# Decoder layers with four attention branches and a gated feed-forward block

A Trainium2 kernel in Tile, and a series of changes to it. Each change is traced through the code, then its result is given.

The kernel runs `depth` layers over 512 tokens and a model width of 1024: a normalised mixing block with MoBA-style, forgetting, latent and dilated attention, an output projection, and a SiLU-gated feed-forward block. Each fp32 operand of a projection is split into a high and a low `F32R` part, and `mm3` adds three TensorE products per term in a PSUM bank. Weights arrive through `wraw` and are split by ScalarE and by VectorE or GpSimd into `whi` and `wlo`, or into a pair given by `into=`. `weave` interleaves attention units with projection steps so that TensorE has work during each softmax. Tile orders engines and DMAs by the tiles they touch, and tagged slots (`ring`, `temp`, `slot…`, the PSUM pools) limit how many tiles are live at once.

## The inputs

The reference program's inputs, by name, type and shape:

~~~text
x: float32 [1, 512, 1024]
positions: int32 [1, 512]
w_in: float32 [2, 1024, 2660]
b_forget: float32 [2, 4]
g_mla_q: float32 [2, 192]
w_mla_q_up: float32 [2, 192, 384]
g_mla_kv: float32 [2, 128]
w_mla_kv_up: float32 [2, 128, 512]
w_out: float32 [2, 1024, 1024]
g_pre_mix: float32 [2, 1024]
g_post_mix: float32 [2, 1024]
w_gate: float32 [2, 1024, 2816]
w_up: float32 [2, 1024, 2816]
w_down: float32 [2, 2816, 1024]
g_pre_ffn: float32 [2, 1024]
g_post_ffn: float32 [2, 1024]
~~~

## The kernel

This version passes the check below.

~~~python
import math
from contextlib import ExitStack
import numpy as np
import concourse.bass as bass
import concourse.tile as tile
from concourse import mybir
from concourse._compat import with_exitstack
F32 = mybir.dt.float32
F32R = mybir.dt.float32r
I32 = mybir.dt.int32
AF = mybir.ActivationFunctionType
ALU = mybir.AluOpType
PSUM = bass.MemoryType.PSUM
P = 128
S = 512
NR = 16
NTMP = 7
WRAW = 4
WSPL = 6
PRW = 896
PTW = 256
PTB = 2
PT3 = 1
AHEAD = 0
PE_MANUAL = False
START = ["Activation", "DVE", "Pool"]
PSHARE_MIX = 5
PSHARE_FFN = 100
HEAD_SPANS = [(0, 2), (2, 4)]
NT = S // P
D = 1024
KD = D // P
FF = 2816
KF = FF // P
EPS = 1e-6
NEG = -1e30
C_MOBA, C_FOX, C_LAT, C_DIL = 0, 768, 1536, 1892
N_LAT = 356
L_CQ, L_CKV, L_KR = 4, 196, 324
K_ID, K_TRI, K_CAUSAL, K_DIL, K_SGN, K_FQ, K_FR = 0, 128, 256, 768, 1280, 1281, 1282
K_ALL = K_FR + 16
def _constants():
    c = np.zeros((P, K_ALL), np.float32)
    p = np.arange(P)
    c[:, K_ID:K_ID + P] = np.eye(P)
    c[:, K_TRI:K_TRI + P] = p[:, None] <= p[None, :]
    d = p[:, None] - np.arange(S)[None, :] + (S - P)
    c[:, K_CAUSAL:K_CAUSAL + S] = np.where(d >= 0, 0.0, NEG)
    m = (d <= 128).astype(int) + (d % 4 == 0) + (d % 16 == 0)
    c[:, K_DIL:K_DIL + S] = np.where((d >= 0) & (m > 0), np.log(np.maximum(m, 1)), NEG)
    c[:, K_SGN] = np.where(p % 64 < 32, -1.0, 1.0)
    c[:, K_FQ] = (10000.0 ** (-(p % 32) / 32.0)).astype(np.float32)
    c[:, K_FR:K_FR + 16] = (10000.0 ** (-np.arange(16) / 16.0)).astype(np.float32)
    return c
def _two_pi_parts():
    parts, rest = [], 2.0 * math.pi
    for _ in range(3):
        e = math.floor(math.log2(rest)) - 7
        v = math.floor(rest / 2.0 ** e) * 2.0 ** e
        parts.append(v)
        rest -= v
    parts.append(float(np.float32(rest)))
    return parts
def f32(ap):
    return ap.bitcast(F32)
@with_exitstack
def decoder(ctx, tc, x, positions, w_in, b_forget, g_mla_q, w_mla_q_up, g_mla_kv, w_mla_kv_up,
            w_out, g_pre_mix, g_post_mix, w_gate, w_up, w_down, g_pre_ffn, g_post_ffn, consts, out):
    nc = tc.nc
    depth = w_in.shape[0]
    keep = ctx.enter_context(tc.tile_pool(name="keep", bufs=1))
    wp = ctx.enter_context(tc.tile_pool(name="wp", bufs=1))
    small = ctx.enter_context(tc.tile_pool(name="small", bufs=8))
    ps_mm = ctx.enter_context(tc.tile_pool(name="ps_mm", bufs=3, space=PSUM))
    ps_s = ctx.enter_context(tc.tile_pool(name="ps_s", bufs=2, space=PSUM))
    ps_t = ctx.enter_context(tc.tile_pool(name="ps_t", bufs=2, space=PSUM))
    ps_o = ctx.enter_context(tc.tile_pool(name="ps_o", bufs=1, space=PSUM))
    def bank(pool, name):
        return pool.tile([P, 512], F32, name=name, tag=pool.name)
    scratch = ctx.enter_context(tc.tile_pool(name="scratch", bufs=1, space=bass.MemoryType.DRAM))
    x_mid = [scratch.tile([S, D], F32, name=f"x_mid{l}") for l in range(depth - 1)]
    def R(dt, name):
        return keep.tile([P, 512], dt, name=name, tag="ring", bufs=NR)
    def T(dt, name):
        return keep.tile([P, 512], dt, name=name, tag="temp", bufs=NTMP)
    def slot(tag, dt, name):
        n = 6 if tag == "E" else 4
        return keep.tile([P, n, 512], dt, name=name, tag="slot" + tag)[:, 0:4, :]
    def load_x(l, t):
        xt = [R(F32, "xt") for _ in range(2)]
        src = x[0] if l == 0 else x_mid[l - 1]
        for c in range(2):
            nc.sync.dma_start(xt[c], src[t * P:(t + 1) * P, 512 * c:512 * c + 512])
        return xt
    cst = keep.tile([P, K_ALL], F32, name="cst")
    x0 = load_x(0, 0)
    nc.scalar.dma_start(cst[:, K_ID:K_TRI], consts[:, K_ID:K_TRI])
    ident = cst[:, K_ID:K_ID + P]
    tri = cst[:, K_TRI:K_TRI + P]
    ones = keep.tile([P, P], F32, name="ones")
    nc.vector.memset(ones, 1.0)
    warm = small.tile([P, 1], F32, name="warm", tag="warm", bufs=1)
    nc.scalar.activation(warm, ones[:, 0:1], AF.Square)
    mhalf = keep.tile([P, 2], F32, name="mhalf")
    nc.vector.memset(mhalf, -0.5)
    cosT = keep.tile([P, S], F32, name="cosT")
    sinT = keep.tile([P, S], F32, name="sinT")
    cosN = keep.tile([P, NT, 16], F32, name="cosN")
    sinN = keep.tile([P, NT, 16], F32, name="sinN")
    pt3h = [keep.tile([P, 256], F32R, name=f"pt3h{i}") for i in range(PT3)]
    pt3l = [keep.tile([P, 256], F32R, name=f"pt3l{i}") for i in range(PT3)]
    for z in pt3h + pt3l:
        nc.vector.memset(f32(z[:, 0:P]), 0.0)
    def gain(src, l, queue=nc.scalar):
        g = [R(F32, "gain") for _ in range(2)]
        for c in range(2):
            queue.dma_start(g[c], src[l:l + 1, 512 * c:512 * c + 512].broadcast_to([P, 512]))
        return g
    chunk_no = [0]
    pool_share = [PSHARE_MIX]
    def weights(src, shape, parts=P, into=None):
        raw = wp.tile([P] + shape, F32, name="wraw", tag="wraw", bufs=WRAW)
        if into is None:
            hi = wp.tile([P] + shape, F32R, name="whi", tag="whi", bufs=WSPL)
            lo = wp.tile([P] + shape, F32R, name="wlo", tag="wlo", bufs=WSPL)
        else:
            hi, lo = into
        nc.sync.dma_start(raw[:parts], src)
        nc.scalar.copy(hi[:parts], raw[:parts])
        chunk_no[0] += 1
        if chunk_no[0] % pool_share[0] == 0:
            nc.gpsimd.tensor_tensor(lo[:parts], raw[:parts], f32(hi[:parts]), op=ALU.subtract)
        else:
            nc.vector.tensor_tensor(lo[:parts], raw[:parts], f32(hi[:parts]), op=ALU.subtract)
        return hi, lo
    def w_cols(l, c0, n, k0, kn):
        return w_in[l, k0 * P:(k0 + kn) * P, c0:c0 + n].rearrange("(k p) c -> p k c", p=P)
    def weights_v(l, c0, i):
        return weights(w_cols(l, c0, 256, 2 * i, 2), [2, 256])
    def mm3(ps, a_hi, a_lo, b_hi, b_lo, start, stop):
        nc.tensor.matmul(ps, a_hi, b_hi, start=start, stop=False)
        nc.tensor.matmul(ps, a_hi, b_lo, start=False, stop=False)
        nc.tensor.matmul(ps, a_lo, b_hi, start=False, stop=stop)
    def rstd(ss, n, w=1):
        r = small.tile([P, w], F32, name="rstd", tag="rstd")
        nc.vector.tensor_scalar(r, ss, 1.0 / n, EPS, op0=ALU.mult, op1=ALU.add)
        nc.gpsimd.tensor_tensor(r, r, mhalf[:, 0:w], op=ALU.pow)
        return r
    def pre_norm(t, xt, g, h):
        hn, r = norm_stats(xt)
        return norm_turn(t, norm_apply(xt, g, hn, r), h)
    def norm_stats(xt):
        ss = small.tile([P, 2], F32, name="ss", tag="ss")
        hn = [T(F32, "hn") for _ in range(2)]
        for j in range(2):
            nc.scalar.activation(hn[j], xt[j], AF.Square, accum_out=ss[:, j:j + 1])
        return hn, post_norm_prep(ss)
    def norm_apply(xt, g, hn, r):
        pts = []
        for j in range(2):
            nc.vector.scalar_tensor_tensor(hn[j], xt[j], r, g[j], op0=ALU.mult, op1=ALU.mult)
            pt = bank(ps_t, "hnT")
            for k in range(4):
                nc.tensor.transpose(pt[:, k * P:(k + 1) * P], hn[j][:, k * P:(k + 1) * P], ident)
            pts.append(pt)
        return pts
    def norm_turn(t, pts, h):
        for j in range(2):
            v = pts[j].rearrange("p (k t) -> p k t", k=4)
            hi, lo = [h[i][j][:, :, t * P:(t + 1) * P] for i in range(2)]
            last = nc.scalar.copy(hi, v), nc.vector.tensor_tensor(lo, v, f32(hi), op=ALU.subtract)
        return last
    def post_norm_prep(ss, r_of=D):
        tot = small.tile([P, 1], F32, name="sst", tag="sst")
        nc.vector.tensor_tensor(tot, ss[:, 0:1], ss[:, 1:2], op=ALU.add)
        return rstd(tot, r_of)
    def rope_tables():
        pos = T(F32, "pos")
        posn = small.tile([P, NT], F32, name="posn", tag="posn", bufs=1)
        posi = T(I32, "posi")
        posni = small.tile([P, NT], I32, name="posni", tag="posni", bufs=1)
        nc.scalar.dma_start(posi, positions[0:1, :].broadcast_to([P, S]))
        nc.scalar.dma_start(posni, positions.rearrange("o (t p) -> p (o t)", p=P))
        nc.vector.tensor_copy(pos, posi)
        nc.vector.tensor_copy(posn, posni)
        nc.vector.tensor_scalar(pos, pos, cst[:, K_FQ:K_FQ + 1], None, op0=ALU.mult)
        angn = small.tile([P, NT * 16], F32, name="angn", tag="angn", bufs=1)
        for t in range(NT):
            nc.vector.tensor_scalar(angn[:, 16 * t:16 * (t + 1)], cst[:, K_FR:K_FR + 16], posn[:, t:t + 1], None, op0=ALU.mult)
        kn = small.tile([P, NT * 16], F32, name="kn", tag="kn", bufs=1)
        magic = 1.5 * 2.0 ** 23
        pi = 3.1415925
        for ang, k, ct, st in ((angn, kn, cosN.rearrange("p t j -> p (t j)"), sinN.rearrange("p t j -> p (t j)")),
                               (pos, f32(posi), cosT, sinT)):
            nc.vector.tensor_scalar(k, ang, 1.0 / (2.0 * math.pi), magic, op0=ALU.mult, op1=ALU.add)
            nc.vector.tensor_scalar(k, k, magic, None, op0=ALU.subtract)
            for c in _two_pi_parts():
                nc.vector.scalar_tensor_tensor(ang, k, -c, ang, op0=ALU.mult, op1=ALU.add)
            nc.vector.tensor_scalar(ang, ang, pi, -pi, op0=ALU.min, op1=ALU.max)
            nc.vector.tensor_scalar(k, ang, -1.0, None, op0=ALU.mult)
            nc.vector.tensor_tensor(k, k, ang, op=ALU.max)
            nc.vector.tensor_scalar(k, k, -1.0, math.pi / 2.0, op0=ALU.mult, op1=ALU.add)
            nc.scalar.activation(ct, k, AF.Sin)
            nc.scalar.activation(st, ang, AF.Sin)
        nc.vector.tensor_scalar(sinT, sinT, cst[:, K_SGN:K_SGN + 1], None, op0=ALU.mult)
    def mixing(l, h_in, in_slots, out_slots, w_first):
        def hh(k, ts=slice(0, S)):
            return h_in[0][k // 4][:, k % 4, ts]
        def hl(k, ts=slice(0, S)):
            return h_in[1][k // 4][:, k % 4, ts]
        mix = {}
        def proj_v(c0, tag):
            w = []
            vt = new_v(tag)
            def fetch():
                w.extend(w_first if w_first and c0 == C_FOX + 512 else [weights_v(l, c0, i) for i in range(4)])
            def step(t):
                ps = bank(ps_mm, "ps_v")
                ts = slice(t * P, (t + 1) * P)
                for k in range(KD):
                    hi, lo = w[k // 2]
                    mm3(ps[:, 0:256], hh(k, ts), hl(k, ts), hi[:, k % 2, :], lo[:, k % 2, :], k == 0, k == KD - 1)
                    yield 0.33
                put_v(vt, t, ps[:, 0:256].rearrange("p (a b d) -> p a b d", a=2, b=2))
            return vt, [(None if t else fetch, lambda t=t: step(t), 2.6) for t in range(NT)]
        def new_v(tag):
            return slot(tag, F32R, "v").rearrange("p t (c d) -> p t c d", d=64)
        def put_v(vt, t, src):
            v = vt[:, t].rearrange("p (a c) d -> p a c d", a=2)
            hi, lo = v[:, :, 0:4:3, :], v[:, :, 1:3, :]
            nc.scalar.copy(hi, src)
            nc.vector.tensor_tensor(lo, src, f32(hi), op=ALU.subtract)
        def fetch_T(c0):
            return [weights(w_cols(l, c0, P, 4 * i, 4), [4, P]) for i in range(2)]
        def proj_T(w):
            ps = bank(ps_mm, "ps_qk")
            for i in range(2):
                hi, lo = w[i]
                for j in range(4):
                    k = 4 * i + j
                    mm3(ps, hi[:, j, :], lo[:, j, :], hh(k), hl(k), k == 0, k == KD - 1)
                    yield 0.65
            return ps
        def rope(ps, scale):
            a = T(F32, "rope_a")
            b = T(F32, "rope_b")
            nc.scalar.mul(a, ps, scale)
            for i in range(4):
                o = i ^ 1
                nc.scalar.dma_start(b[32 * o:32 * o + 32, :], a[32 * i:32 * i + 32, :])
            nc.vector.tensor_tensor(a, a, cosT, op=ALU.mult)
            nc.gpsimd.tensor_tensor(b, b, sinT, op=ALU.mult)
            nc.vector.tensor_tensor(a, a, b, op=ALU.add)
            return a
        def q_pair(src, scale):
            r = []
            for i in range(2):
                q = R(F32R, "q_stk")
                own, oth = slice(64 * i, 64 * i + 64), slice(64 - 64 * i, 128 - 64 * i)
                nc.scalar.mul(q[own], src[own], scale)
                nc.vector.scalar_tensor_tensor(q[oth], src[own], scale, f32(q[own]), op0=ALU.mult, op1=ALU.subtract)
                r.append(q)
            return r
        def k_pair(src):
            r = []
            kl = R(F32R, "kl_stk")
            for i in range(2):
                kh = R(F32R, "kh_stk")
                own, oth = slice(64 * i, 64 * i + 64), slice(64 - 64 * i, 128 - 64 * i)
                nc.scalar.copy(kh[own], src[own])
                nc.scalar.copy(kh[oth], src[own])
                nc.vector.tensor_tensor(kl[own], src[own], f32(kh[own]), op=ALU.subtract)
                r.append((kh, kl[own]))
            return r
        def proj_qk(c0, rotary):
            passes = {}
            q = {}
            w = {}
            def fetch(j):
                w[j] = fetch_T(c0 + P * (2 * (j % 2) + j // 2))
            def step_q(i):
                ps = yield from proj_T(w[2 * i])
                q[i] = q_pair(rope(ps, 0.125), 1.0) if rotary else q_pair(ps, 0.125)
            def step_k(i):
                ps = yield from proj_T(w[2 * i + 1])
                for j, (kh, kl) in enumerate(k_pair(rope(ps, 1.0) if rotary else ps)):
                    passes[2 * i + j] = [(q[i][j], kh), (q[i][j][64 * j:64 * j + 64], kl)]
            return passes, [(lambda j=j: fetch(j), lambda j=j: (step_k if j % 2 else step_q)(j // 2), 5.2) for j in range(4)]
        units_done = [0]
        half_mix = {}
        park = {}
        def attention(e0, tag, passes, vt, bias, spans, outer):
            units = [(h, sp) for sp in spans for h in range(4)] if outer else [(h, sp) for h in range(4) for sp in spans]
            return [(attend(e0, tag, h, sp[0], sp[1], passes, vt, bias), sum(sp) * (sp[1] - sp[0]) + sp[1], lambda h=h: h in passes)
                    for h, sp in units]
        def run(steps):
            for fetch, go, _ in steps:
                if fetch:
                    fetch()
                for _ in go():
                    pass
        def weave(parts):
            steps = [st for _, fill in parts for st in fill]
            pending = [st[0] for st in steps]
            def stream():
                for i, (_, go, _) in enumerate(steps):
                    upto = next((j for j in range(i + 1, len(steps)) if steps[j][0]), i) if AHEAD else i
                    for j in range(upto + 1):
                        if pending[j]:
                            pending[j]()
                            pending[j] = None
                    yield from go()
            work = stream()
            owed = [0.0]
            def spend(cost):
                owed[0] += cost
                while owed[0] > 0:
                    got = next(work, None)
                    if got is None:
                        owed[0] = 0.0
                        return
                    owed[0] -= got
            plan = []
            for units, fill in parts:
                rate = sum(f[2] for f in fill) / sum(u[1] for u in units)
                plan += [(gen, rate * weight, ready) for gen, weight, ready in units]
            def begin(i):
                while not plan[i][2]():
                    owed[0] -= next(work)
                next(plan[i][0])
            guard = tc.manual_schedule(engines={mybir.EngineType.PE}) if PE_MANUAL else ExitStack()
            with guard:
                begin(0)
                for i, (gen, cost, _) in enumerate(plan):
                    if i + 1 < len(plan):
                        begin(i + 1)
                    for _ in gen:
                        spend(cost / 3)
                spend(1e9)
        def attend(e0, tag, h, qa, qb, passes, vt, bias):
            neg = small.tile([P, NT], F32, name="neg", tag="neg", bufs=3)
            den = small.tile([P, NT], F32, name="den", tag="den", bufs=3)
            inv = small.tile([P, NT], F32, name="inv", tag="inv", bufs=3)
            pr = keep.tile([P, PRW], F32, name="pr", tag="pr", bufs=2)
            offs = {}
            off = 0
            for qt in range(qa, qb):
                nk = (qt + 1) * P
                ps = bank(ps_s, "ps_s")
                w = max(256, nk)
                n = len(passes[h])
                for i, (a, b) in enumerate(passes[h]):
                    nc.tensor.matmul(ps[:, 0:w], a[:, qt * P:(qt + 1) * P], b[:, 0:w], start=i == 0, stop=i == n - 1)
                p = pr[:, off:off + nk]
                nc.vector.tensor_tensor_reduce(p, ps[:, 0:nk], bias(h, qt, p), scale=-1.0, scalar=3e38,
                                               op0=ALU.add, op1=ALU.min, accum_out=neg[:, qt:qt + 1])
                nc.scalar.activation(p, p, AF.Exp, bias=neg[:, qt:qt + 1], scale=-1.0, accum_out=den[:, qt:qt + 1])
                nc.vector.reciprocal(inv[:, qt:qt + 1], den[:, qt:qt + 1])
                nc.vector.tensor_scalar(p, p, inv[:, qt:qt + 1], None, op0=ALU.mult)
                offs[qt] = off
                off += nk
            yield
            ncol = (qb - qa) * P
            po = bank(ps_o, "ps_o")
            ops = {}
            def turn(kt):
                q0 = max(kt, qa)
                n = (qb - q0) * P
                pt = bank(ps_t, "pT")
                for qt in range(q0, qb):
                    nc.tensor.transpose(pt[:, (qt - q0) * P:(qt - q0 + 1) * P], pr[:, offs[qt] + kt * P:offs[qt] + (kt + 1) * P], ident)
                if n > P:
                    th = keep.tile([P, PTW], F32R, name="pth", tag="pth", bufs=PTB)
                    tl = keep.tile([P, PTW], F32R, name="ptl", tag="ptl", bufs=PTB)
                    wh, wl = th[:, 0:n], tl[:, 0:n]
                    ops[kt] = (wh, wl, po[:, (q0 - qa) * P:ncol])
                else:
                    i = units_done[0] % PT3
                    units_done[0] += 1
                    wh, wl = pt3h[i][:, P:], pt3l[i][:, P:]
                    ops[kt] = (pt3h[i], pt3l[i], po[:, ncol - 256:ncol])
                nc.scalar.copy(wh, pt[:, 0:n])
                nc.vector.tensor_tensor(wl, pt[:, 0:n], f32(wh), op=ALU.subtract)
            def weigh(kt):
                mh, ml, o = ops[kt]
                v = vt[:, kt, 2 * h:2 * h + 2, :].rearrange("p a d -> p (a d)")
                nc.tensor.matmul(o, v, mh, start=kt == 0, stop=False)
                nc.tensor.matmul(o, v, ml, start=False, stop=kt == qb - 1)
            turn(0)
            turn(1)
            yield
            weigh(0)
            if qb > 2:
                turn(2)
            yield
            weigh(1)
            if qb > 2:
                turn(3)
            yield
            for kt in range(2, qb):
                weigh(kt)
            e = e0 + h // 2
            cols = slice(qa * P, qb * P)
            own, oth = slice(64 * (h % 2), 64 * (h % 2) + 64), slice(64 - 64 * (h % 2), 128 - 64 * (h % 2))
            if h % 2 == 0:
                half_mix[e, qa] = (T(F32, "mixf"), T(F32, "mixt"))
            mf, mt = half_mix[e, qa]
            nc.scalar.copy(mt[own, 0:ncol], po[oth, 0:ncol])
            nc.vector.tensor_tensor(mf[own, 0:ncol], po[own, 0:ncol], mt[own, 0:ncol], op=ALU.add)
            if h % 2 == 1:
                if e0 not in mix:
                    m = slot(tag, F32R, "mix")
                    for i in range(2):
                        mix[e0 + i] = (m[:, 2 * i, :], m[:, 2 * i + 1, :])
                mh, ml = mix[e]
                nc.scalar.copy(mh[:, cols], mf[:, 0:ncol])
                nc.gpsimd.tensor_tensor(ml[:, cols], mf[:, 0:ncol], f32(mh[:, cols]), op=ALU.subtract)
        def window(col):
            return lambda h, qt, tmp: cst[:, col + (NT - 1 - qt) * P:col + S]
        vt_fox, steps = proj_v(C_FOX + 512, out_slots[0])
        run(steps)
        lat = slot(out_slots[3], F32, "lat")
        lat = [lat[:, t, :] for t in range(NT)]
        acc = [bank(ps_mm, "ps_lat") for _ in range(3)] + [bank(ps_o, "ps_lat")]
        for k in range(KD):
            hi, lo = weights(w_in[l, k * P:(k + 1) * P, C_LAT:C_LAT + N_LAT], [N_LAT])
            for t in range(NT):
                ts = slice(t * P, (t + 1) * P)
                mm3(acc[t][:, 0:N_LAT], hh(k, ts), hl(k, ts), hi, lo, k == 0, k == KD - 1)
        for t in range(NT):
            nc.scalar.copy(lat[t][:, 0:N_LAT], acc[t][:, 0:N_LAT])
        if l == 0:
            with tc.issue_after(normed[0].ins):
                nc.scalar.dma_start(cst[:, K_TRI:], consts[:, K_TRI:])
        bf = small.tile([P, 4], F32, name="bf", tag="bf", bufs=1)
        nc.gpsimd.dma_start(bf, b_forget[l:l + 1, :].broadcast_to([P, 4]))
        fg = small.tile([P, NT, 4], F32, name="fg", tag="fg", bufs=1)
        ab = small.tile([P, NT, 4], F32, name="ab", tag="fab", bufs=1)
        ex = small.tile([P, NT, 4], F32, name="ex", tag="fex", bufs=1)
        up = small.tile([P, NT, 4], F32, name="up", tag="fup", bufs=1)
        for t in range(NT):
            nc.vector.tensor_tensor(fg[:, t, :], lat[t][:, 0:4], bf, op=ALU.add)
        nc.vector.tensor_scalar(ab, fg, -1.0, None, op0=ALU.mult)
        nc.vector.tensor_tensor(ab, ab, fg, op=ALU.min)
        nc.scalar.activation(ex, ab, AF.Exp)
        nc.vector.tensor_scalar(up, ex, 1.0, None, op0=ALU.add)
        nc.vector.tensor_scalar(ab, up, -1.0, None, op0=ALU.add)
        nc.vector.tensor_tensor(ex, ex, ab, op=ALU.subtract)
        nc.scalar.activation(ab, up, AF.Ln)
        nc.vector.reciprocal(up, up)
        nc.vector.tensor_tensor(ex, ex, up, op=ALU.mult)
        nc.vector.tensor_tensor(ab, ab, ex, op=ALU.add)
        nc.vector.tensor_scalar(fg, fg, 0.0, None, op0=ALU.min)
        nc.vector.tensor_tensor(fg, fg, ab, op=ALU.subtract)
        psc = bank(ps_s, "ps_cum")
        for t in range(NT):
            for u in range(t + 1):
                nc.tensor.matmul(psc[:, 4 * t:4 * t + 4], ones if u < t else tri, fg[:, u, :], start=u == 0, stop=u == t)
        cum = small.tile([P, NT, 4], F32, name="cum", tag="cum", bufs=1)
        ncum = small.tile([P, NT, 4], F32, name="ncum", tag="ncum", bufs=1)
        pv = psc[:, 0:16].rearrange("p (t h) -> p t h", h=4)
        nc.vector.tensor_copy(cum, pv)
        nc.vector.tensor_scalar(ncum, pv, -1.0, None, op0=ALU.mult)
        ncb = {}
        def fox_bias(h, qt, tmp):
            if h not in ncb:
                ps = bank(ps_s, "ps_ncb")
                for t in range(NT):
                    nc.tensor.matmul(ps[:, t * P:(t + 1) * P], ncum[:, t, h:h + 1].to_broadcast([P, P]), ident, start=True, stop=True)
                ncb[h] = T(F32, "ncb")
                nc.scalar.copy(ncb[h], ps)
            nk = (qt + 1) * P
            nc.vector.scalar_tensor_tensor(tmp, ncb[h][:, 0:nk], cum[:, qt, h:h + 1], window(K_CAUSAL)(h, qt, tmp),
                                           op0=ALU.add, op1=ALU.add)
            return tmp
        fox_passes, fox_qk = proj_qk(C_FOX, False)
        if l == 0:
            with tc.issue_after(normed[0].ins), tc.issue_after(normed[1].ins):
                rope_tables()
        gq = keep.tile([P, 192], F32, name="gq", tag="gq", bufs=1)
        gkv = keep.tile([P, P], F32, name="gkv", tag="gkv", bufs=1)
        nc.gpsimd.dma_start(gq, g_mla_q[l:l + 1, :].broadcast_to([P, 192]))
        nc.gpsimd.dma_start(gkv, g_mla_kv[l:l + 1, :].broadcast_to([P, P]))
        jk = T(F32, "jk")
        pq0, pq1 = bank(ps_t, "cq0T"), bank(ps_t, "cq1T")
        pkv = bank(ps_s, "ckvT")
        for t in range(NT):
            ss = small.tile([P, 2], F32, name="ss2", tag="ss2")
            zq, zkv = lat[t][:, L_CQ:L_CKV], lat[t][:, L_CKV:L_KR]
            nc.scalar.activation(jk[:, 0:192], zq, AF.Square, accum_out=ss[:, 0:1])
            nc.scalar.activation(jk[:, 192:320], zkv, AF.Square, accum_out=ss[:, 1:2])
            r = small.tile([P, 2], F32, name="r2", tag="r2")
            nc.vector.tensor_scalar(r[:, 0:1], ss[:, 0:1], 1.0 / 192, EPS, op0=ALU.mult, op1=ALU.add)
            nc.vector.tensor_scalar(r[:, 1:2], ss[:, 1:2], 1.0 / 128, EPS, op0=ALU.mult, op1=ALU.add)
            nc.gpsimd.tensor_tensor(r, r, mhalf, op=ALU.pow)
            nc.vector.scalar_tensor_tensor(zq, zq, r[:, 0:1], gq, op0=ALU.mult, op1=ALU.mult)
            nc.vector.scalar_tensor_tensor(zkv, zkv, r[:, 1:2], gkv, op0=ALU.mult, op1=ALU.mult)
            ts = slice(t * P, (t + 1) * P)
            nc.tensor.transpose(pq0[:, ts], lat[t][:, L_CQ:L_CQ + P], ident)
            nc.tensor.transpose(pq1[0:64, ts], lat[t][:, L_CQ + P:L_CKV], ident)
            nc.tensor.transpose(pkv[:, ts], zkv, ident)
        def split(src, rows=P):
            hi, lo = R(F32R, "sp_hi"), R(F32R, "sp_lo")
            nc.scalar.copy(hi[0:rows], src)
            nc.vector.tensor_tensor(lo[0:rows], src, f32(hi[0:rows]), op=ALU.subtract)
            return hi[0:rows], lo[0:rows]
        q0, q1, kvT = split(pq0), split(pq1[0:64], 64), split(pkv)
        run(fox_qk[:1])
        wq0 = weights(w_mla_q_up[l, 0:P, :], [384])
        wq1 = weights(w_mla_q_up[l, P:192, :], [384], 64)
        wkv = weights(w_mla_kv_up[l], [512])
        nat = keep.tile([P, 8, 4, 96], F32, name="nat", tag="slotE")
        qn = [nat[:, t] for t in range(NT)]
        kn = [nat[:, NT + t] for t in range(NT)]
        vt_mla = new_v(out_slots[1])
        def rope_nat(x1, x2, c, s, o1, o2, t1):
            nc.vector.tensor_tensor(o1, x1, c, op=ALU.mult)
            nc.vector.tensor_tensor(t1, x2, s, op=ALU.mult)
            nc.vector.tensor_tensor(o1, o1, t1, op=ALU.subtract)
            nc.vector.tensor_tensor(o2, x2, c, op=ALU.mult)
            nc.vector.tensor_tensor(t1, x1, s, op=ALU.mult)
            nc.vector.tensor_tensor(o2, o2, t1, op=ALU.add)
        for t in range(NT):
            ts = slice(t * P, (t + 1) * P)
            ps = bank(ps_mm, "ps_qup")
            mm3(ps[:, 0:384], q0[0][:, ts], q0[1][:, ts], wq0[0], wq0[1], True, False)
            mm3(ps[:, 0:384], q1[0][:, ts], q1[1][:, ts], wq1[0][0:64], wq1[1][0:64], False, True)
            qr = small.tile([P, 4, 32], F32, name="qr", tag="qr", bufs=2)
            t1 = small.tile([P, 4, 16], F32, name="t1", tag="t1", bufs=2)
            pv = ps[:, 0:384].rearrange("p (h d) -> p h d", h=4)
            nc.scalar.mul(qn[t][:, :, 0:64], pv[:, :, 0:64], 96.0 ** -0.5)
            nc.scalar.mul(qr, pv[:, :, 64:96], 96.0 ** -0.5)
            rope_nat(qr[:, :, 0:16], qr[:, :, 16:32], cosN[:, t, None, :].to_broadcast([P, 4, 16]),
                     sinN[:, t, None, :].to_broadcast([P, 4, 16]), qn[t][:, :, 64:80], qn[t][:, :, 80:96], t1)
            ps = bank(ps_mm, "ps_kvup")
            mm3(ps, kvT[0][:, ts], kvT[1][:, ts], wkv[0], wkv[1], True, True)
            kv = ps.rearrange("p (h c d) -> p h c d", h=4, c=2)
            nc.scalar.copy(kn[t][:, :, 0:64], kv[:, :, 0, :])
            put_v(vt_mla, t, ps.rearrange("p (a b c d) -> p a b c d", a=2, b=2, c=2)[:, :, :, 1, :])
            rk = small.tile([P, 32], F32, name="rk", tag="rk", bufs=2)
            rope_nat(lat[t][:, L_KR:L_KR + 16], lat[t][:, L_KR + 16:L_KR + 32], cosN[:, t, :], sinN[:, t, :],
                     rk[:, 0:16], rk[:, 16:32], t1[:, 0, :])
            nc.vector.tensor_copy(kn[t][:, :, 64:96], rk[:, None, :].to_broadcast([P, 4, 32]))
        run(fox_qk[1:2])
        mla_passes = {}
        def mla_head(h):
            qk = []
            for src in (qn, kn):
                pt = bank(ps_t, "natT")
                for t in range(NT):
                    nc.tensor.transpose(pt[0:96, t * P:(t + 1) * P], src[t][:, h, :], ident)
                qk.append(split(pt[0:96], 96))
            (qh, ql), (kh, kl) = qk
            mla_passes[h] = [(qh, kh), (ql, kh), (qh, kl)]
            yield 0.9
        heads = [(None, lambda h=h: mla_head(h), 0.9) for h in range(4)]
        vt_moba, v_moba = proj_v(C_MOBA + 512, out_slots[2])
        moba_passes, moba_qk = proj_qk(C_MOBA, True)
        dil_passes, dil_qk = proj_qk(C_DIL, True)
        run(heads[:1])
        vt_dil, v_dil = proj_v(C_DIL + 512, "E")
        causal = window(K_CAUSAL)
        early, late = [2, 3, 4, 5, 0, 1], [6, 7]
        wo = {}
        xt = []
        gains = []
        h2 = []
        park = {}
        def fetch_early(c):
            for e in early:
                wo[e, c] = weights(w_out[l, e * P:(e + 1) * P, 512 * c:512 * c + 512], [512])
        def fetch_late(c):
            q = slot(in_slots[1 + 2 * c], F32R, "wlate")
            for i, e in enumerate(late):
                wo[e, c] = weights(w_out[l, e * P:(e + 1) * P, 512 * c:512 * c + 512], [512],
                                   into=(q[:, 2 * i, :], q[:, 2 * i + 1, :]))
        def project(t, c, es):
            ts = slice(t * P, (t + 1) * P)
            ps = bank(ps_mm, "ps_out")
            for i, e in enumerate(es):
                mm3(ps, mix[e][0][:, ts], mix[e][1][:, ts], *wo[e, c], i == 0, i == len(es) - 1)
                yield 0.65
            return ps
        def parked(t, c):
            if c == 0:
                if not park:
                    park["q"] = slot(in_slots[2], F32, "park")
                park[t, c] = park["q"][:, t, :]
            else:
                park[t, c] = keep.tile([P, PRW], F32, name="park", tag="pr", bufs=2)[:, 0:512]
            return park[t, c]
        def step_first(t, c, es):
            ps = yield from project(t, c, es)
            nc.scalar.copy(parked(t, c), ps)
        def close(t, ys):
            ss = small.tile([P, 2], F32, name="ssp", tag="ssp")
            for c in range(2):
                jk = T(F32, "jk2")
                nc.scalar.activation(jk, ys[c], AF.Square, accum_out=ss[:, c:c + 1])
                nc.vector.tensor_tensor(park[t, c], ys[c], gains[0][c], op=ALU.mult)
            r = post_norm_prep(ss)
            for c in range(2):
                nc.vector.scalar_tensor_tensor(xt[t][c], park[t, c], r, xt[t][c], op0=ALU.mult, op1=ALU.add)
            pre_norm(t, xt[t], gains[1], h2)
        def prepare():
            gains.extend([gain(g_post_mix, l), gain(g_pre_ffn, l)])
            xt.extend(load_x(l, t) for t in range(NT))
            h2.extend(new_h(out_slots))
            fetch_early(1)
        def step_last(t):
            ps = yield from project(t, 1, early + late)
            parked(t, 1)
            close(t, [park[t, 0], ps])
        def step_close(t):
            for c in range(2):
                ps = yield from project(t, c, late)
                nc.vector.tensor_tensor(park[t, c], ps, park[t, c], op=ALU.add)
            close(t, [park[t, 0], park[t, 1]])
        def fetch_first():
            fetch_early(0)
            fetch_late(0)
            fetch_late(1)
        fox = attention(2, "M0", fox_passes, vt_fox, fox_bias, HEAD_SPANS, False)
        mla = attention(4, "M1", mla_passes, vt_mla, causal, HEAD_SPANS, False)
        moba = attention(0, "M2", moba_passes, vt_moba, causal, HEAD_SPANS, False)
        dil = attention(6, in_slots[0], dil_passes, vt_dil, window(K_DIL), [(0, 2), (2, 4)], True)
        weave([(fox, fox_qk[2:] + v_moba + heads[1:]),
               (mla, v_dil + moba_qk[:2]),
               (moba, moba_qk[2:] + dil_qk),
               (dil[0:4], [(fetch_first, lambda: step_first(2, 0, early), 3.9), (None, lambda: step_first(3, 0, early), 3.9)]),
               (dil[4:8], [(None, lambda: step_first(0, 0, early + late), 5.2), (None, lambda: step_first(1, 0, early + late), 5.2),
                           (prepare, lambda: step_last(0), 5.2), (None, lambda: step_last(1), 5.2)])])
        run([(None, lambda t=t: step_first(t, 1, early), 0) for t in (2, 3)])
        run([(None, lambda t=t: step_close(t), 0) for t in (2, 3)])
        return xt, h2
    def ffn(l, xt, h, f_slots, after):
        fq = []
        for tag in f_slots + ["M0", "M1"]:
            q = slot(tag, F32, "f")
            fq += [q[:, i, :] for i in range(4)]
        def w_of(src, j):
            cs = slice(j * P, (j + 1) * P)
            return [weights(src[l, 4 * i * P:4 * (i + 1) * P, cs].rearrange("(k p) c -> p k c", p=P), [4, P]) for i in range(2)]
        def block(ps, w, hs):
            for k in range(KD):
                hi, lo = w[k // 4]
                mm3(ps[:, hs], hi[:, k % 4, :], lo[:, k % 4, :], h[0][k // 4][:, k % 4, hs], h[1][k // 4][:, k % 4, hs],
                    k == 0, k == KD - 1)
        for j in range(KF):
            if j == 0:
                wg, wu, wg1 = w_of(w_gate, 0), w_of(w_up, 0), w_of(w_gate, 1)
                pg, pu, pg1 = bank(ps_mm, "ps_g"), bank(ps_mm, "ps_u"), bank(ps_mm, "ps_g")
                for hs in (slice(0, 256), slice(256, 512)):
                    for ps, w in ((pg, wg), (pu, wu), (pg1, wg1)):
                        block(ps, w, hs)
            else:
                if j == 1:
                    pg = pg1
                else:
                    wg, pg = w_of(w_gate, j), bank(ps_mm, "ps_g")
                    block(pg, wg, slice(0, 512))
                wu, pu = w_of(w_up, j), bank(ps_mm, "ps_u")
                block(pu, wu, slice(0, 512))
            f = fq[j]
            nc.scalar.activation(f, pg, AF.Silu)
            nc.vector.tensor_tensor(f, f, pu, op=ALU.mult)
        tail = 3
        gpost = gain(g_post_ffn, l)
        acc = [[bank(p, "ps_d") for p in ps] for ps in ((ps_t, ps_t), (ps_s, ps_s), (ps_mm, ps_mm), (ps_mm, ps_o))]
        def load(j):
            fh, fl = T(F32R, "fh"), T(F32R, "fl")
            nc.scalar.copy(fh, fq[j])
            nc.vector.tensor_tensor(fl, fq[j], f32(fh), op=ALU.subtract)
            return fh, fl, [weights(w_down[l, j * P:(j + 1) * P, 512 * c:512 * c + 512], [512]) for c in range(2)]
        def step(t, j, fh, fl, w, cs=(0, 1)):
            ts = slice(t * P, (t + 1) * P)
            for c in cs:
                mm3(acc[t][c], fh[:, ts], fl[:, ts], w[c][0], w[c][1], j == 0, j == KF - 1)
        for j in range(KF - tail):
            ops = load(j)
            for t in range(NT):
                step(t, j, *ops)
        ops = [load(j) for j in range(KF - tail, KF)]
        for t in range(NT):
            for c in range(2):
                for i in range(tail):
                    step(t, KF - tail + i, *ops[i], cs=(c,))
            y = [R(F32, "y") for _ in range(2)]
            ss = small.tile([P, 2], F32, name="ssp", tag="ssp")
            for c in range(2):
                jk = T(F32, "jk3")
                nc.scalar.activation(jk, acc[t][c], AF.Square, accum_out=ss[:, c:c + 1])
                nc.vector.tensor_tensor(y[c], acc[t][c], gpost[c], op=ALU.mult)
            r = post_norm_prep(ss)
            for c in range(2):
                nc.vector.scalar_tensor_tensor(xt[t][c], y[c], r, xt[t][c], op0=ALU.mult, op1=ALU.add)
            after(t)
    def new_h(slots):
        tiles = [slot(s, F32R, "h") for s in slots]
        return (tiles[0:2], tiles[2:4])
    set_a, set_b = ["0", "1", "2", "3"], ["4", "5", "6", "7"]
    g = gain(g_pre_mix, 0, nc.sync)
    h = new_h(set_a)
    xt = {0: x0}
    w_first = []
    with tc.manual_schedule(engines={getattr(mybir.EngineType, e) for e in START}):
        st, tr = {0: norm_stats(x0)}, {}
        for t in range(NT):
            w_first.append(weights_v(0, C_FOX + 512, t))
            if t + 1 < NT:
                xt[t + 1] = load_x(0, t + 1)
                st[t + 1] = norm_stats(xt[t + 1])
            normed = norm_turn(t, norm_apply(xt[t], g, *st[t]), h)
    for l in range(depth):
        pool_share[0] = PSHARE_MIX
        xt, h = mixing(l, h, set_a, set_b, w_first if l == 0 else None)
        nxt = []
        def after(t):
            dst = out[0] if l + 1 == depth else x_mid[l]
            for c in range(2):
                nc.sync.dma_start(dst[t * P:(t + 1) * P, 512 * c:512 * c + 512], xt[t][c])
            if l + 1 < depth:
                if not nxt:
                    nxt.append(gain(g_pre_mix, l + 1))
                    nxt.append(new_h(set_b))
                pre_norm(t, xt[t], nxt[0], nxt[1])
        pool_share[0] = PSHARE_FFN
        ffn(l, xt, h, set_a, after)
        if nxt:
            h = nxt[1]
        set_a, set_b = set_b, set_a
_INS = ["x", "positions", "w_in", "b_forget", "g_mla_q", "w_mla_q_up", "g_mla_kv", "w_mla_kv_up", "w_out",
        "g_pre_mix", "g_post_mix", "w_gate", "w_up", "w_down", "g_pre_ffn", "g_post_ffn"]
def kernel(**inputs):
    import concourse.bacc as bacc
    from concourse.bass_utils import run_bass_kernel_spmd
    nc = bacc.Bacc("TRN2", target_bir_lowering=False, num_devices=1)
    arrays, args = {}, []
    named = [(n, np.ascontiguousarray(inputs[n])) for n in _INS] + [("consts", _constants())]
    for name, a in named:
        arrays[f"in_{name}_dram"] = a
        args.append(nc.dram_tensor(f"in_{name}_dram", a.shape, mybir.dt.from_np(a.dtype), kind="ExternalInput").ap())
    o = nc.dram_tensor("out_0_dram", (1, S, D), F32, kind="ExternalOutput").ap()
    with tile.TileContext(nc) as tc:
        decoder(tc, *args, o)
    r = run_bass_kernel_spmd(nc, [arrays], core_ids=[0])
    return r.results[0]["out_0_dram"]
~~~

## The check

Each version is built for the chip and then run in the instruction-level simulator with its race detector on. The run must end, and the outputs must be finite and agree with the reference within bounds. A version can fail by a data race (a PSUM bank conflict among them), a semaphore race, a deadlock, NaN or inf, wrong values, a read of memory that it has not written, or a refusal by the build. The simulator fills memory that was never written with NaN and refuses most reads of bytes that still belong to an earlier tile. Tile gives a tile its slot at its first write; tiles of one tag take their slots in the order in which the code first writes them, while other ready work may be reordered; a deadlock over slots is found when the kernel is built.

## Change 1, to the kernel above

~~~diff
--- before.py
+++ after.py
@@ -14,15 +14,19 @@
 P = 128
 S = 512
 NR = 16
-NTMP = 7
+NTMP = 6
+NHALF = 4
 WRAW = 4
 WSPL = 6
 PRW = 896
 PTW = 256
 PTB = 2
 PT3 = 1
+QAT = 0
+KAT = 0
 AHEAD = 0
 PE_MANUAL = False
+STARTORDER = "s0 a0 w0 t0 w1 w2 w3 s1 a1 s2 t1 a2 s3 t2 a3 t3"
 START = ["Activation", "DVE", "Pool"]
 PSHARE_MIX = 5
 PSHARE_FFN = 100
~~~

This change lowers `NTMP` from 7 to 6, so the `temp` tag has six slots, and adds the constants `NHALF`, `QAT`, `KAT` and `STARTORDER`. Two things are to be checked: whether six `temp` slots serve the `ncb`, `mixf`, `mixt` and rope tiles live together in `weave`, and whether `jk3` in `ffn` can get a slot when the three tail `fh`/`fl` pairs hold six.

`T` hands out `[P, 512]` tiles of tag `temp` with `bufs=NTMP`, now six; no line reads the four new constants. In `weave` an even head of fox, mla or moba writes one `mixf`/`mixt` pair per span, and the next odd head reads both pairs, so four tiles are live. Fox adds `ncb[h]`, last read in the `bias` of that head's second span, ahead of the first write of `ncb[h + 1]`: five. Rope tiles come only from `moba_qk` and `dil_qk`, woven with heads that have no `ncb`: four plus `rope_a` and `rope_b` is six. The dil units keep one pair live beside `jk2` and two `hn`.

In the tail of `ffn`, three `fh`/`fl` pairs fill all six slots until the matmuls of `t == 3` have read them, so `jk3` of `t == 0` waits. Those matmuls write `acc` banks held since `j == 0` and read six `whi` and six `wlo`, which `WSPL` covers. They read nothing made from `jk3`, so they run as ready work, the pairs are released, and `jk3` gets its slot.

Verdict: it passes the check.

Result: the version passed the check.

## Change 2, to the kernel above

~~~diff
--- before.py
+++ after.py
@@ -23,6 +23,7 @@
 PT3 = 1
 AHEAD = 0
 PE_MANUAL = False
+STARTORDER = "s0 a0 w0 t0 w1 w2 w3 s1 a1 s2 t1 a2 s3 t2 a3 t3"
 START = ["Activation", "DVE", "Pool"]
 PSHARE_MIX = 5
 PSHARE_FFN = 100
@@ -418,17 +419,21 @@
         def window(col):
             return lambda h, qt, tmp: cst[:, col + (NT - 1 - qt) * P:col + S]
         vt_fox, steps = proj_v(C_FOX + 512, out_slots[0])
-        run(steps)
         lat = slot(out_slots[3], F32, "lat")
         lat = [lat[:, t, :] for t in range(NT)]
-        acc = [bank(ps_mm, "ps_lat") for _ in range(3)] + [bank(ps_o, "ps_lat")]
-        for k in range(KD):
-            hi, lo = weights(w_in[l, k * P:(k + 1) * P, C_LAT:C_LAT + N_LAT], [N_LAT])
-            for t in range(NT):
-                ts = slice(t * P, (t + 1) * P)
-                mm3(acc[t][:, 0:N_LAT], hh(k, ts), hl(k, ts), hi, lo, k == 0, k == KD - 1)
+        steps[0][0]()
+        lat_hi = keep.tile([P, KD, N_LAT], F32R, name="lat_hi", tag="slotE")
+        lat_lo = [slot(s, F32R, "lat_lo") for s in out_slots[1:3]]
+        wl = [weights(w_in[l, k * P:(k + 1) * P, C_LAT:C_LAT + N_LAT], [N_LAT],
+                      into=(lat_hi[:, k, :], lat_lo[k // 4][:, k % 4, 0:N_LAT])) for k in range(KD)]
         for t in range(NT):
-            nc.scalar.copy(lat[t][:, 0:N_LAT], acc[t][:, 0:N_LAT])
+            for _ in steps[t][1]():
+                pass
+            ps = bank(ps_mm, "ps_lat")
+            ts = slice(t * P, (t + 1) * P)
+            for k in range(KD):
+                mm3(ps[:, 0:N_LAT], hh(k, ts), hl(k, ts), *wl[k], k == 0, k == KD - 1)
+            nc.scalar.copy(lat[t][:, 0:N_LAT], ps[:, 0:N_LAT])
         if l == 0:
             with tc.issue_after(normed[0].ins):
                 nc.scalar.dma_start(cst[:, K_TRI:], consts[:, K_TRI:])
~~~

This change splits all the latent weights up front into `lat_hi` and `lat_lo`, placed in `slotE` and two out slots, and alternates the value and latent projections per row tile. Two things are to be checked: whether `lat_hi` and `lat_lo` fit their slots and are released before `nat`, `vt_mla` and `vt_moba` need them, and whether alternating `ps_v` and `ps_lat` always find a `ps_mm` bank.

`lat_hi` is 8 × 356 = 2,848 fp32 in `slotE`, which holds 6 × 512 = 3,072. Each `lat_lo` tile has four rows of 512, and chunk `k` uses columns 0 to 355 of row `k % 4`. Through `into=` the eight chunks take only `wraw` slots, returned once the copy and the subtract have read them. The last readers of `lat_hi` and `lat_lo` are the `ps_lat` matmuls of `t == 3`. `nat`, `vt_mla` and `vt_moba` are first written later in the code, so each waits only on earlier matmuls, which need none of the three.

`ps_mm` has three banks, first written as `ps_v`, `ps_lat`, `ps_v`, `ps_lat` and so on, eight tiles of 256 or 356 columns, each inside one 512-column bank. `put_v` empties a `ps_v` into `vt_fox`; `nc.scalar.copy` empties a `ps_lat` into `lat`. Every operand of either group, the four value chunks in four of six `wlo` slots and all of `wl`, can be complete without a `ps_mm` bank. Each tile therefore finishes and hands its bank on.

Verdict: it passes the check.

Result: the version passed the check.

## Change 3, on top of change 2

~~~diff
--- before.py
+++ after.py
@@ -423,9 +423,14 @@
         lat = [lat[:, t, :] for t in range(NT)]
         steps[0][0]()
         lat_hi = keep.tile([P, KD, N_LAT], F32R, name="lat_hi", tag="slotE")
-        lat_lo = [slot(s, F32R, "lat_lo") for s in out_slots[1:3]]
-        wl = [weights(w_in[l, k * P:(k + 1) * P, C_LAT:C_LAT + N_LAT], [N_LAT],
-                      into=(lat_hi[:, k, :], lat_lo[k // 4][:, k % 4, 0:N_LAT])) for k in range(KD)]
+        lat_lo = slot(out_slots[1], F32R, "lat_lo").rearrange("p a b -> p (a b)")
+        wl = []
+        for k in range(KD):
+            if (k + 1) * N_LAT <= 4 * 512:
+                lo = lat_lo[:, k * N_LAT:(k + 1) * N_LAT]
+            else:
+                lo = wp.tile([P, N_LAT], F32R, name="wlo", tag="wlo", bufs=WSPL)
+            wl.append(weights(w_in[l, k * P:(k + 1) * P, C_LAT:C_LAT + N_LAT], [N_LAT], into=(lat_hi[:, k, :], lo)))
         for t in range(NT):
             for _ in steps[t][1]():
                 pass
@@ -709,13 +714,19 @@
     xt = {0: x0}
     w_first = []
     with tc.manual_schedule(engines={getattr(mybir.EngineType, e) for e in START}):
-        st, tr = {0: norm_stats(x0)}, {}
-        for t in range(NT):
-            w_first.append(weights_v(0, C_FOX + 512, t))
-            if t + 1 < NT:
-                xt[t + 1] = load_x(0, t + 1)
-                st[t + 1] = norm_stats(xt[t + 1])
-            normed = norm_turn(t, norm_apply(xt[t], g, *st[t]), h)
+        st, tr = {}, {}
+        for o in STARTORDER.split():
+            t = int(o[1])
+            if o[0] == "s":
+                if t:
+                    xt[t] = load_x(0, t)
+                st[t] = norm_stats(xt[t])
+            elif o[0] == "a":
+                tr[t] = norm_apply(xt[t], g, *st[t])
+            elif o[0] == "w":
+                w_first.append(weights_v(0, C_FOX + 512, t))
+            else:
+                normed = norm_turn(t, tr[t], h)
     for l in range(depth):
         pool_share[0] = PSHARE_MIX
         xt, h = mixing(l, h, set_a, set_b, w_first if l == 0 else None)
~~~

This change packs `lat_lo` into one out slot, puts the chunks that do not fit into `wlo` tiles, and drives the start phase from `STARTORDER`. Two things are to be checked: whether those `wlo` tiles can get slots among `WSPL` while the weights of `proj_v` hold theirs, and whether the `STARTORDER` sequence gives each `norm_apply` its statistics and free `ps_t` banks.

The test `(k + 1) * N_LAT <= 4 * 512` holds for `k` 0 to 4, since 5 × 356 = 1,780 and 6 × 356 = 2,136. Chunks 5, 6 and 7 take `wlo` tiles. `w_first` already holds four of the six `wlo` slots, last read by the value step of `t == 3`. Chunks 5 and 6 take the other two, and the subtract for chunk 7 waits.

The `ps_mm` tiles are first written in the order `ps_v`, `ps_lat` per row. `put_v` empties the first three `ps_v`, but each `ps_lat` sums over all eight chunks and stops at the `b_lo` matmul of `k == 7`. The `ps_lat` of rows 0, 1 and 2 so hold all three banks. The `ps_v` of row 3 waits for a bank, the bank for chunk 7, chunk 7 for a `wlo` slot, and that slot for the row 3 value step.

In `STARTORDER` every `a` follows its `s`, and each `t` empties two `ps_t` banks before the next `a`. The start phase completes; the circle behind it cannot move.

Verdict: it deadlocks.

Result: the version deadlocked.

~~~text
DeadlockException: Deadlock detected!
Tile bf_6913 (needed by I-6914, InstDMACopy from kernel.py::446) is waiting for a slot of tag 'bf' (without tag= or offset=, a tile's tag is its name) of pool 'small' (bufs=1); all of that tag's slots are held by bf_502.
Tile gq_6950 (needed by I-6952, InstDMACopy from kernel.py::492) is waiting for a slot of tag 'gq' (without tag= or offset=, a tile's tag is its name) of pool 'keep' (bufs=1); all of that tag's slots are held by gq_579.
Tile gkv_6951 (needed by I-6953, InstDMACopy from kernel.py::493) is waiting for a slot of tag 'gkv' (without tag= or offset=, a tile's tag is its name) of pool 'keep' (bufs=1); all of that tag's slots are held by gkv_580.
[cut]
~~~

## Change 4, on top of change 2

This one passes the check and is taken as given; later changes start from it.

~~~diff
--- before.py
+++ after.py
@@ -709,13 +709,19 @@
     xt = {0: x0}
     w_first = []
     with tc.manual_schedule(engines={getattr(mybir.EngineType, e) for e in START}):
-        st, tr = {0: norm_stats(x0)}, {}
-        for t in range(NT):
-            w_first.append(weights_v(0, C_FOX + 512, t))
-            if t + 1 < NT:
-                xt[t + 1] = load_x(0, t + 1)
-                st[t + 1] = norm_stats(xt[t + 1])
-            normed = norm_turn(t, norm_apply(xt[t], g, *st[t]), h)
+        st, tr = {}, {}
+        for o in STARTORDER.split():
+            t = int(o[1])
+            if o[0] == "s":
+                if t:
+                    xt[t] = load_x(0, t)
+                st[t] = norm_stats(xt[t])
+            elif o[0] == "a":
+                tr[t] = norm_apply(xt[t], g, *st[t])
+            elif o[0] == "w":
+                w_first.append(weights_v(0, C_FOX + 512, t))
+            else:
+                normed = norm_turn(t, tr[t], h)
     for l in range(depth):
         pool_share[0] = PSHARE_MIX
         xt, h = mixing(l, h, set_a, set_b, w_first if l == 0 else None)
~~~

## Change 5, on top of change 4

~~~diff
--- before.py
+++ after.py
@@ -419,21 +419,17 @@
         def window(col):
             return lambda h, qt, tmp: cst[:, col + (NT - 1 - qt) * P:col + S]
         vt_fox, steps = proj_v(C_FOX + 512, out_slots[0])
+        run(steps)
         lat = slot(out_slots[3], F32, "lat")
         lat = [lat[:, t, :] for t in range(NT)]
-        steps[0][0]()
-        lat_hi = keep.tile([P, KD, N_LAT], F32R, name="lat_hi", tag="slotE")
-        lat_lo = [slot(s, F32R, "lat_lo") for s in out_slots[1:3]]
-        wl = [weights(w_in[l, k * P:(k + 1) * P, C_LAT:C_LAT + N_LAT], [N_LAT],
-                      into=(lat_hi[:, k, :], lat_lo[k // 4][:, k % 4, 0:N_LAT])) for k in range(KD)]
+        acc = [bank(ps_mm, "ps_lat") for _ in range(3)] + [bank(ps_o, "ps_lat")]
+        for k in range(KD):
+            hi, lo = weights(w_in[l, k * P:(k + 1) * P, C_LAT:C_LAT + N_LAT], [N_LAT])
+            for t in range(NT):
+                ts = slice(t * P, (t + 1) * P)
+                mm3(acc[t][:, 0:N_LAT], hh(k, ts), hl(k, ts), hi, lo, k == 0, k == KD - 1)
         for t in range(NT):
-            for _ in steps[t][1]():
-                pass
-            ps = bank(ps_mm, "ps_lat")
-            ts = slice(t * P, (t + 1) * P)
-            for k in range(KD):
-                mm3(ps[:, 0:N_LAT], hh(k, ts), hl(k, ts), *wl[k], k == 0, k == KD - 1)
-            nc.scalar.copy(lat[t][:, 0:N_LAT], ps[:, 0:N_LAT])
+            nc.scalar.copy(lat[t][:, 0:N_LAT], acc[t][:, 0:N_LAT])
         if l == 0:
             with tc.issue_after(normed[0].ins):
                 nc.scalar.dma_start(cst[:, K_TRI:], consts[:, K_TRI:])
~~~

This change restores the latent projection that runs after all value steps, with weights in `whi`/`wlo` and four accumulators `acc`, and keeps the `STARTORDER` start loop. Two things are to be checked: whether the three `ps_mm` banks and one `ps_o` bank are free for `acc` once the `ps_v` tiles are evacuated, and whether `w_first` releases its `whi` and `wlo` slots as the latent chunks need them.

`run(steps)` puts all four value steps ahead of `acc` in the code, so the `ps_mm` tag serves four `ps_v` tiles first. Each `ps_v` is read by the copy and the subtract of `put_v` into `vt_fox`, which need no bank, and is then released. `acc` takes the three `ps_mm` banks plus the one `ps_o` bank, which no earlier tile of the layer uses. Each holds one group of 356 columns, inside the 512 fp32 of a bank that the Trainium skill, "PSUM — Partial Sum Buffer", allows a matmul. All four stay live until `k == KD - 1` and ask for no fifth bank.

`STARTORDER` appends `w0` to `w3` in that order, so `w[k // 2]` picks the right chunk. They hold four of six `whi` and `wlo` slots; latent chunks 0 and 1 take the other two. Chunk 2 waits for `w_first[0]`, last read by the value step of `t == 3`, which reads no latent chunk. Chunk `k` itself is released after the `mm3` calls of its four rows into banks already held, so each later chunk finds a slot.

Verdict: it passes the check.

Result: the version passed the check.
